# A change to a kernel

A Trainium2 kernel in raw Bass. Each change is traced through the code before it is run; then its result is given, and at the end why.

## The inputs

From the reference program:

~~~python
D_MODEL = 1024
BATCH = 1
SEQ = 256
DEPTH = 1
HG_HEADS = 4
HG_DK = 128
HG_DV = 128
HG_KEY_WIDTH = HG_HEADS * HG_DK
HG_WIDTH = HG_HEADS * HG_DV
HG_CHUNK = 64
MB_HEADS = 8
MB_DH = 64
MB_WIDTH = MB_HEADS * MB_DH
MB_BLOCK = 256
MB_TOPK = 3
MB_QCHUNK = 16
REL_BUCKETS = 32
REL_MAX_DIST = 128
N_GROUPS = 4
EXPERTS_PER_GROUP = 8
N_EXPERTS = N_GROUPS * EXPERTS_PER_GROUP
TOP_K = 2
EXPERT_HIDDEN = 512
MOE_BLOCK = 128
DN_ALPHA = (2.0 * DEPTH) ** 0.25
DN_BETA = (8.0 * DEPTH) ** -0.25
NORM_EPS = 1e-5
IN_SIZES = (HG_KEY_WIDTH, HG_KEY_WIDTH, HG_WIDTH, HG_WIDTH, MB_WIDTH, MB_WIDTH, MB_WIDTH, D_MODEL, D_MODEL)
IN_COLS = sum(IN_SIZES)
DEPTH_2 = 2
N_MIXERS = 4
N_META = 16
Q_BLOCK = 128
EPS = 1e-6
POOL_WINDOWS = (2, 4, 8, 16)
N_POOL_GROUPS = len(POOL_WINDOWS)
POOL_GROUP = D_MODEL // N_POOL_GROUPS
N_HEADS = 16
HEAD_DIM = D_MODEL // N_HEADS
MLA_HEADS = 16
MLA_Q_RANK = 384
MLA_KV_RANK = 256
MLA_NOPE = 64
MLA_ROPE = 32
MLA_V = 64
ROPE_THETA = 10000.0
def setup_inputs(seed=0):
    out = dict(first_inputs(seed))
    for name, value in second_inputs(seed + 1).items():
        if name != "x":
            out[name + "_2"] = value
    return out
def setup_inputs(seed=0):
    import zlib
    import numpy as np
    out = dict(_drawn_inputs(seed))
    spreads = {}
    factors = {'b_in': 3.787,
     'lb_logits': 5.752,
     'hg_norm_g': 3.24,
     'rel_bias': 3.893,
     'b_group': 4.096,
     'b_expert': 7.213,
     'ln2_b': 13.742,
     'norm_mix_2': 3.107,
     'norm_ffn_2': 3.443,
     'pool_scale_2': 3.699,
     'final_norm_2': 8.03}
    for name, (base, spread) in spreads.items():
        noise = np.random.default_rng([zlib.crc32(name.encode()), seed]).standard_normal(out[name].shape)
        drawn = base * np.exp(spread * noise) if base else spread * noise
        out[name] = __import__('jax').numpy.asarray(drawn.astype(out[name].dtype))
    for name, factor in factors.items():
        out[name] = (out[name] * factor).astype(out[name].dtype)
    return out
~~~

## The kernel

This version passes the check below. Parts that the changes do not touch are left out, as marked.

~~~python
import math
import numpy as np
import concourse.bass as bass
from concourse import mybir
F32 = mybir.dt.float32
F32R = mybir.dt.float32r
U32 = mybir.dt.uint32
I32 = mybir.dt.int32
ALU = mybir.AluOpType
ACT = mybir.ActivationFunctionType
AX = mybir.AxisListType.X
D = 1024
S = 256
NMETA = 16
L = S + NMETA
DFF = 2816
ALPHA = 2.0 ** 0.25
CAP = 64
KEEP = CAP
NE = 32
OVR = S - CAP
FAR = 1.0e6
BANDW = 416
POOLW = 4 * BANDW + 8 * L
HIDE = -(2.0 ** 99)
ATILES = ((0, 0, 256, 0), (128, 112, 144, 256), (256, 240, 16, 400))
AW = 416
CM = {}
# ... lines 29 to 33 left out
CMW = _at
PC = {}
# ... lines 36 to 39 left out
PCW = _at
def shape_constants():
    p = np.arange(128)
    cm = np.zeros((128, CMW), np.float32)
    def put(name, a):
        o, w = CM[name]
        cm[:, o:o + w] = a
# ... lines 47 to 52 left out
    for m in (64, 32, 16, 8, 4, 2, 1):
        same = (p[:, None] // (2 * m)) == (p[None, :] // (2 * m))
        masks.append(same & (p[:, None] % (2 * m) < m) & (p[None, :] % (2 * m) >= m))
    masks.append(np.eye(128, dtype=bool))
    put("masks", np.concatenate(masks, 1).astype(np.float32))
    put("iota", np.arange(256)[None, :])
# ... lines 59 to 86 left out
class Queue:
    def __init__(self, eng, sem):
        self.eng, self.sem, self.n, self.seen = eng, sem, 0, {}
    def wait(self, *tokens):
        for t in tokens:
            if t is not None and self.seen.get(t[0].name, 0) < t[1]:
                self.seen[t[0].name] = t[1]
                self.eng.wait_ge(t[0], t[1])
    def go(self, f):
        self.n += 1
        f(self.eng).then_inc(self.sem, 1)
        return self.sem, self.n
    def quiet(self, f):
        f(self.eng)
def build(nc, t, out):
    sems = []
    def sem(name):
        s = nc.alloc_semaphore(name)
        sems.append(s)
        return s
    pe, act, dve, pool, sp = (Queue(q, sem(n)) for q, n in (
        (nc.tensor, "s_pe"), (nc.scalar, "s_act"), (nc.vector, "s_dve"), (nc.gpsimd, "s_pool"), (nc.sync, "s_sp")))
    dma_count = {}
    def dma(q, dst, src, s, **kw):
        dma_count[s.name] = dma_count.get(s.name, 0) + 16
        q.quiet(lambda e: e.dma_start(dst, src, **kw).then_inc(s, 16))
        return s, dma_count[s.name]
    base = (nc.sbuf_base + 63) // 64 * 64
    KB = 1024
    def sb(name, cols, at, dt=F32, rows=128):
        return nc.alloc_sbuf_tensor_at(name, [rows, cols], dt, offset=base + at)
    def view(x, off, dims, p0=0, rows=128):
        a = x[:, :]
        w = a.ap[0][0]
        return bass.AP(tensor=a.tensor, offset=p0 * w + off, ap=[[w, rows]] + [list(v) for v in dims])
    PS = nc.alloc_psum_tensor("PS", [128, 4096], F32)
    def bank(b, off, *dims, p0=0, rows=128):
        return view(PS, 512 * b + off, dims, p0, rows)
    free = [None] * 8
    def mm(o, a, b, start, stop, last=False, **kw):
        f = lambda e: e.matmul(o, a, b, start=start, stop=stop, **kw)
        return pe.go(f) if last else pe.quiet(f)
    RN, HN = 6, 3
    raw = [sb(f"raw{i}", 2048, 8 * KB * i) for i in range(RN)]
# ... lines 131 to 137 left out
    def con(name, off=0, w=None, p0=0, rows=128):
        o, cw = CM[name]
        return view(cm, o + off, [[1, w or cw]], p0, rows)
    def par(name, i=0, w=1):
        return view(pc, PC[name][0] + i, [[1, w]])
    units = []
    def tcols(w, rows, c0, n):
        return w[rows[0]:rows[1], c0:c0 + n].rearrange("(c p) n -> p c n", p=128)
    win = t["w_in"]
    for nm in ("f", "q", "i", "mq", "mk", "mv", "g"):
        c0 = {"q": 0, "f": 512, "i": 1024, "g": 1536, "mq": 2048, "mk": 2560, "mv": 3072}[nm]
        for j in range(2):
            units.append((nm, j, tcols(win, (0, D), c0 + 256 * j, 256), 256, 8))
    for nm, c0 in (("ga", 3584), ("gb", 4608)):
        for j in range(4):
            units.append((nm, j, tcols(win, (0, D), c0 + 256 * j, 256), 256, 8))
    for nm in ("w_proj_a", "w_proj_b"):
        for j in range(2):
            units.append((nm, j, tcols(t[nm], (0, 512), 512 * j, 512), 512, 4))
    for j in range(4):
        units.append(("w_out", j, tcols(t["w_out"], (0, D), 256 * j, 256), 256, 8))
    def gu(e):
        for j in range(4):
            units.append(("gu", (e, j), tcols(t["w_gate_up"][e], (256 * j, 256 * j + 256), 0, 1024), 1024, 2))
    def dn(e):
        for j in range(2):
            units.append(("dn", (e, j), tcols(t["w_down"][e], (256 * j, 256 * j + 256), 0, 1024), 1024, 2))
    for e in range(NE):
        gu(e)
        if e:
            dn(e - 1)
    dn(NE - 1)
    def ffn_units(i):
        for f in range(11):
            units.append(("fg", (i, f), tcols(t["ffn_w_gate"][i], (0, D), 256 * f, 256), 256, 8))
            units.append(("fu", (i, f), tcols(t["ffn_w_up"][i], (0, D), 256 * f, 256), 256, 8))
        for c in range(4):
            for k in range(3):
                n = 8 if k < 2 else 6
                units.append(("fd", (i, c, k), tcols(t["ffn_w_down"][i], (1024 * k, 1024 * k + 128 * n), 256 * c, 256), 256, n))
    for g in range(4):
        units.append(("pw", g, tcols(t["pool_w"][g], (0, 256), 0, 256), 256, 2))
    ffn_units(0)
    for j in range(4):
        for i in range(3):
            units.append(("qkv", (i, j), tcols(t["sb_w_qkv"], (0, D), 1024 * i + 256 * j, 256), 256, 8))
    for j in range(4):
        units.append(("wo", j, tcols(t["sb_w_o"], (0, 768), 256 * j, 256), 256, 6))
    units.append(("wo", 4, tcols(t["sb_w_o"], (768, 1024), 0, 1024), 1024, 2))
    ffn_units(1)
    NU = len(units)
    s_raw = [sem(f"s_raw{i}") for i in range(RN)]
    loaded, hi_tok, lo_tok, used = {}, {}, {}, {}
    E0 = next(i for i, u in enumerate(units) if u[0] == "gu")
    EN = 5
    rbuf = lambda i: extra[i - E0] if E0 <= i < E0 + EN else raw[(i if i < E0 else i - EN) % RN]
    s_ex = [sem(f"s_ex{i}") for i in range(EN)]
    extra = {}
    def load(i):
        if i >= NU:
            return
        _, _, src, n, c = units[i]
        prev = i - RN - EN if E0 + EN <= i < E0 + EN + RN else i - RN
        if prev >= 0:
            sp.wait(hi_tok[prev], lo_tok[prev])
        loaded[i] = dma(sp, view(rbuf(i), 0, [[n, c], [1, n]]), src, s_raw[(i if i < E0 else i - EN) % RN])
    state = {"prepped": 0, "next": 0}
    def prep():
        i = state["prepped"]
        if i >= NU:
            return
        state["prepped"] += 1
        kind, _, _, n, c = units[i]
        r, h, l = (view(x, 0, [[1, n * c]]) for x in (rbuf(i), hi[i % HN], lo[i % HN]))
        hf = view(hi[i % HN], 0, [[1, n * c]]).bitcast(F32)
        act.wait(loaded[i], used.get(i - HN))
        hi_tok[i] = act.go(lambda e: e.copy(h, r))
        q = pool if kind == "dn" and units[i][1][1] == 0 or i in (E0 + 1, E0 + 2) else dve
        q.wait(loaded[i], hi_tok[i], used.get(i - HN))
        lo_tok[i] = q.go(lambda e: e.tensor_tensor(l, r, hf, ALU.subtract))
        if i < E0:
            load(i + RN if i + RN < E0 else i + RN + EN)
        elif i >= E0 + EN:
            load(i + RN)
    class Unit:
        pass
    def take(kind, tag, ahead=2):
        i = state["next"]
        state["next"] += 1
        assert units[i][0] == kind and units[i][1] == tag, (units[i][:2], kind, tag)
        while state["prepped"] <= min(i + ahead, NU - 1):
            prep()
        pe.wait(hi_tok[i], lo_tok[i])
        u = Unit()
        n = units[i][3]
        u.i = i
        u.h = lambda k, c0, w: view(hi[i % HN], n * k + c0, [[1, w]])
        u.l = lambda k, c0, w: view(lo[i % HN], n * k + c0, [[1, w]])
        return u
    def release(u, tok):
        used[u.i] = tok
    def stationary_w(u, o, m, ks, xh, xl, start=True, stop=True, need=None):
        for n, k in enumerate(ks):
            if need is not None:
                pe.wait(*need[k])
            a, b = start and n == 0, stop and n == len(ks) - 1
            mm(o, u.h(n, 128 * m, 128), xh(k), a, False)
            mm(o, u.h(n, 128 * m, 128), xl(k), False, False)
            tok = mm(o, u.l(n, 128 * m, 128), xh(k), False, b, last=(n == len(ks) - 1))
        return tok
    def moving_w(u, o, c0, w, ks, xh, xl, start=True, stop=True):
        for n, k in enumerate(ks):
            a, b = start and n == 0, stop and n == len(ks) - 1
            mm(o, xh(k), u.h(n, c0, w), a, False)
            mm(o, xl(k), u.h(n, c0, w), False, False)
            tok = mm(o, xh(k), u.l(n, c0, w), False, b, last=(n == len(ks) - 1))
        return tok
    at = A0
    def area(name, cols, dt=F32, rows=128):
        nonlocal at
        x = sb(name, cols, at, dt, rows)
        at += 4 * cols
        return x
    XH, XL = area("XH", 2048, F32R), area("XL", 2048, F32R)
    QT, BT, KT, VA, GT = (area(n, 1024) for n in ("QT", "BT", "KT", "VA", "GT"))
    MQ, MK, MV = (area(n, 1024) for n in ("MQ", "MK", "MV"))
    SGA, SGB = area("SGA", 2048), area("SGB", 2048)
    D0, D1 = area("D0", 1024), area("D1", 1024)
    at -= 4096
    SL = area("SL", 1024)
    QE, KE = area("QE", 1024), area("KE", 1024)
    AA0, AA1 = area("AA0", 1024), area("AA1", 512)
    TT = [area(f"TT{i}", 512) for i in range(2)]
    PT = area("PT", 768)
# ... lines 272 to 274 left out
    SCN = sb("SCN", 1024, A0 + 4 * (2048 * 2 + 1024 * 8 + 4096 + 1024))
# ... lines 276 to 279 left out
    d_tab = nc.dram_tensor("d_tab", (8, 384), F32).ap()
    d_o = nc.dram_tensor("d_o", (NE * OVR, D), F32).ap()
    d_y = nc.dram_tensor("d_y", (NE * CAP, D), F32).ap()
    s_x, s_c, s_p, s_r, s_scn, s_hot, s_xt = (sem(n) for n in ("s_x", "s_c", "s_p", "s_r", "s_scn", "s_hot", "s_xt"))
    s_x1 = sem("s_x1")
    tx = []
    for n in range(2):
        half = lambda x: view(x, 1024 * n, [[1, 1024]])
        tx.append(dma(act if n else sp, half(xraw), t["xT"][:, 1024 * n:1024 * n + 1024], (s_x, s_x1)[n]))
    load(0)
    load(1)
# ... lines 291 to 301 left out
    for n in range(2):
# ... lines 303 to 307 left out
        for k in range(4 * n, 4 * n + 4):
            xs_ready[k] = (txh, txl)
    prep()
    xh = lambda k: view(XH, 256 * k, [[1, 256]])
    xl = lambda k: view(XL, 256 * k, [[1, 256]])
# ... lines 313 to 330 left out
    LB, OLB = 24, 28
# ... lines 332 to 334 left out
    def project_t(nm, j, evac):
        b = nproj[0] % 3
        nproj[0] += 1
        u = take(nm, j)
        pe.wait(free[b])
        for m in range(2):
            tok = stationary_w(u, bank(b, 256 * m, [1, 256]), m, range(8), xh, xl, need=xs_ready)
        release(u, tok)
        free[b] = evac(b, tok)
    def project_n(nm, j, row, evac):
        b = nproj[0] % 3
        nproj[0] += 1
        u = take(nm, j)
        pe.wait(free[b], txh, txl, tr, tcm)
        for i in range(2):
            o = bank(b, 256 * i, [1, 256])
            mm(o, con("ones", p0=0, rows=1), view(rowp, row + 256 * j, [[1, 256]], rows=1), True, False)
            tok = moving_w(u, o, 0, 256, range(8), xht(i), xlt(i), start=False)
        release(u, tok)
        free[b] = evac(b, tok)
    fk = {}
    def evac_f(j):
        def f(b, tok):
            act.wait(tok, tp, nb)
            for m in range(2):
                h = 2 * j + m
                act.go(lambda e: e.activation(view(BT, 256 * h, [[1, 256]]), bank(b, 256 * m, [1, 256]), ACT.Sigmoid, bias=par("b_in", 4 + h)))
                r = act.go(lambda e: e.activation(view(KT, 256 * h, [[1, 256]]), bank(b, 256 * m, [1, 256]), ACT.Sigmoid, bias=sm(32 + h), scale=-1.0))
                dve.wait(r, tlb)
                fk["k", h] = dve.go(lambda e: e.tensor_scalar(view(KT, 256 * h, [[1, 256]]), view(KT, 256 * h, [[1, 256]]), sm(OLB + h), None, ALU.mult))
                fk["f", h] = dve.go(lambda e: e.tensor_scalar(view(BT, 256 * h, [[1, 256]]), view(BT, 256 * h, [[1, 256]]), sm(OLB + h), sm(LB + h), ALU.mult, ALU.add))
            return r
        return f
    def evac_act(dst, bcol, func, key):
        def f(b, tok):
            act.wait(tok, tp)
            for m in range(2):
                r = act.go(lambda e, m=m: e.activation(dst(m), bank(b, 256 * m, [1, 256]), func, bias=par("b_in", bcol + m)))
            fk[key] = r
            return r
        return f
    def evac_tok(dst, key):
        def f(b, tok):
            dve.wait(tok)
            r = dve.go(lambda e: e.tensor_copy(dst, bank(b, 0, [256, 2], [1, 256])))
            fk[key] = r
            return r
        return f
    project_t("f", 0, evac_f(0))
    project_t("f", 1, evac_f(1))
    s_tab = sem("s_tab")
    s_tt = [sem("s_tt0"), sem("s_tt1")]
    pe.wait(thot)
    tk = mm(bank(7, 0, [1, 384], rows=8), rbs[:, :], hot[:, :], True, True, last=True)
    dve.wait(tk)
    tk = dve.go(lambda e: e.tensor_copy(wtab[:, :], bank(7, 0, [1, 384], rows=8)))
# ... lines 391 to 393 left out
    def toeplitz(pair, q):
        return dma(q, view(TT[pair % 2], 0, [[256, 2], [1, 256]]),
                   bass.AP(tensor=d_tab.tensor, offset=768 * pair, ap=[[1, 128], [384, 2], [1, 256]]), s_tt[pair % 2])
# ... lines 397 to 400 left out
    DE = [D0, D1]
    LV = [128, 64, 32, 16, 8, 4, 2, 1, 0]
# ... lines 403 to 449 left out
    def level_s(n):
# ... lines 451 to 453 left out
        if m == 128:
            for h in range(4):
                r = mm(bank(3, 128 * h, [1, 128]), view(kx, 256 * h, [[1, 128]]), view(qx, 256 * h + 128, [[1, 128]]), True, True, last=(h == 3))
            dve.wait(r, lev["a"])
            free[3] = dve.go(lambda e: e.tensor_copy(view(AA0, 128, [[256, 4], [1, 128]]), bank(3, 0, [128, 4], [1, 128])))
        else:
            for i in range(2):
                for h in range(4):
                    r = mm(bank(3 + i, 128 * h, [1, 128]), view(kx, 256 * h + 128 * i, [[1, 128]]),
                           view(qx, 256 * h + 128 * i, [[1, 128]]), True, True, last=(h == 3))
                mask = view(cm, CM["masks"][0] + 128 * (n - 1), [[0, 4], [1, 128]]).bitcast(U32)
                o = view(AA0, 0, [[256, 4], [1, 128]]) if i == 0 else view(AA1, 0, [[128, 4], [1, 128]])
# ... lines 466 to 475 left out
    for nm, c0, dst in (("mq", 16, MQ), ("mk", 20, MK)):
        for j in range(2):
            work.append(lambda nm=nm, c0=c0, j=j, dst=dst: project_t(
                nm, j, evac_act(lambda m: view(dst, 256 * (2 * j + m), [[1, 256]]), c0 + 2 * j, ACT.Identity, (nm, j))))
    for j in range(2):
        work.append(lambda j=j: project_n("mv", j, 512, evac_tok(view(MV, 256 * j, [[512, 2], [1, 256]]), ("mv", j))))
    for j in range(2):
        work.append(lambda j=j: project_t("g", j, evac_act(lambda m: view(GT, 256 * (2 * j + m), [[1, 256]]), 12 + 2 * j, ACT.Silu, ("g", j))))
# ... lines 484 to 498 left out
    def gate(nm, j, c0, dst):
        project_t(nm, j, evac_act(lambda m: view(dst, 256 * (2 * j + m), [[1, 256]]), c0 + 2 * j, ACT.Sigmoid, (nm, j)))
    OT = sb("OT", 1024, A0 + 4 * (2048 * 2 + 1024 * 8 + 4096))
    SQ = QE
    OAH = sb("OAH", 1024, A0 + 4 * (2048 * 2), F32R)
    OAL = sb("OAL", 1024, A0 + 4 * (2048 * 2 + 1024), F32R)
    OBH = sb("OBH", 1024, A0 + 4 * (2048 * 2 + 2048), F32R)
    OBL = sb("OBL", 1024, A0 + 4 * (2048 * 2 + 3072), F32R)
# ... lines 507 to 613 left out
    def load_extra(n, off, *toks):
        extra[n] = sb(f"EX{n}", 2048, A0 + off * KB)
        _, _, src, w, c = units[E0 + n]
        sp.wait(*toks)
        loaded[E0 + n] = dma(sp, view(extra[n], 0, [[w, c], [1, w]]), src, s_ex[n])
    load_extra(0, 40, moba["hl"][1], moba["p"], moba["pv"])
# ... lines 620 to 622 left out
    MXH = sb("MXH", 2048, A0, F32R)
    MXL = sb("MXL", 2048, A0 + 8192, F32R)
# ... lines 625 to 658 left out
    LG = sb("LG", 1024, A0 + 56 * KB)
    LBT = sb("LBT", 1024, A0 + 60 * KB)
    s_ln, s_ln2 = sem("s_ln"), sem("s_ln2")
    def bcast_row(q, dst, src, s_ln):
        return dma(q, dst[:, :], bass.AP(tensor=src.tensor, offset=src.offset, ap=[[0, 128], [1, 1024]]), s_ln)
    load_extra(1, 48, *mix_need[3], *mix_need[7])
    WR = sb("WR", 288, A0 + 29 * KB)
# ... lines 666 to 693 left out
    RTR = sb("RTR", 1024, A0 + 24 * KB)
    ST = sb("ST", 64, A0 + 28 * KB)
    def layer_norm(i, xin, g, b, tok, tl, reads=None):
# ... lines 697 to 717 left out
    for i in range(2):
# ... lines 719 to 722 left out
        x1_tok.append(layer_norm(i, X1, LG, LBT, r, tln))
        prep()
    wout_done = used[state["next"] - 1]
    X1T = sb("X1T", 2048, A0 + 32 * KB)
    LT = sb("LT", 256, A0 + 30 * KB + 256, rows=36)
    lt_tok = []
    pe.wait(twr, free[4], tr)
    for i in range(2):
# ... lines 731 to 739 left out
        mm(o, view(rowp, 1024, [[1, 36]], rows=1), con("ones", rows=1), True, False)
        for k in range(8):
            r = mm(o, view(WR, 36 * k, [[1, 36]]), view(X1T, 256 * k + 128 * i, [[1, 128]]), False, k == 7, last=(k == 7))
        act.wait(r)
        lt_tok.append(act.go(lambda e: e.copy(view(LT, 128 * i, [[1, 128]], rows=36), o)))
        act.wait(wout_done)
        h, l, x = (view(y, 1024 * i, [[1, 1024]]) for y in (X1H, X1L, X1))
# ... lines 747 to 756 left out
    UI = sb("UI", 64, A0 + 28 * KB + 256, U32)
    OV, OD, OVM, MAXC = 680, 684, 688, 692
# ... lines 759 to 800 left out
    mm(bank(5, 64, [1, 32]), con("ones"), rt(OS, [1, 32]), True, False)
    r = mm(bank(5, 64, [1, 32]), con("ones"), rt(OS + 32, [1, 32]), False, True, last=True)
    GW = 700
    dve.wait(re)
# ... lines 805 to 827 left out
    DP = 694
# ... lines 829 to 849 left out
    XS = [sb(f"XS{i}", 4096, A0 + 41 * KB + 16 * KB * i, F32R) for i in range(2)]
    SS = [sb(f"SS{i}", 512, A0 + 73 * KB + 2 * KB * i, F32R) for i in range(2)]
    SF = sb("SF", 512, A0 + 29 * KB)
    DG = sb("DG", 8, A0 + 31 * KB)
    T1 = sb("T1", 1024, A0 + 77 * KB, rows=64)
    G1 = sb("G1", 1024, A0 + 81 * KB, rows=64)
    HM = sb("HM", 512, A0 + 85 * KB, rows=64)
    T2 = sb("T2", 1024, A0 + 87 * KB, rows=64)
    YY = [sb(f"YY{i}", 1024, A0 + 91 * KB + 4 * KB * i, rows=64) for i in range(2)]
    HT = [sb(f"HT{i}", 512, A0 + 32 * KB + 2 * KB * i, F32R) for i in range(2)]
    GB, DB, TB, SB_ = 0, 2, 4, (5, 6)
    xs_tok, xs_free, ss_free = {}, [None, None], [None, None]
    ex = {}
    def select(g):
        x = SS[g % 2]
        q = pool if g else dve
        q.wait(tdst, tcm, ss_free[g % 2], ex.get("dg"))
        r = q.go(lambda e: e.tensor_scalar(view(DG, 0, [[1, 4]]), rt(DST, [1, 4]), float(-256 * g), None, ALU.add))
        q.wait(r, ex.get("sf"))
        for i in range(2):
            rs = q.go(lambda e, i=i: e.tensor_scalar(view(SF, 256 * i, [[1, 256]]), con("iota"), view(DG, 2 * i, [[1, 1]]), None, ALU.is_equal))
            r2 = q.go(lambda e, i=i: e.tensor_scalar(view(x, 256 * i, [[1, 256]]), con("iota"), view(DG, 2 * i + 1, [[1, 1]]), None, ALU.is_equal))
        q.wait(r2)
        ex["dg"] = r2
        r = q.go(lambda e: e.tensor_tensor(x[:, :], x[:, :].bitcast(F32), SF[:, :], ALU.add))
        ex["sf"] = r
        ex["sel", g] = r
    def gather(g, ks):
        for k in ks:
            b = SB_[k % 2]
            pe.wait(ex["sel", g], tx1h, tx1l, free[b])
            for half, x in ((0, X1H), (1, X1L)):
                for i in range(2):
                    r = mm(bank(b, 256 * half, [1, 256]), view(x, 1024 * i + 128 * k, [[1, 128]]), view(SS[g % 2], 256 * i, [[1, 256]]),
                           i == 0, i == 1, last=(half == 1 and i == 1))
            act.wait(r, xs_free[g % 2])
            free[b] = act.go(lambda e, b=b, k=k: e.copy(view(XS[g % 2], 512 * k, [[64, 2], [128, 4], [1, 64]]), bank(b, 0, [256, 2], [64, 4], [1, 64])))
            xs_tok[g, k] = free[b]
            if k == 7:
                ss_free[g % 2] = r
                ex["last_gather"] = r
    def up(e):
        g = e // 4
        for j in range(4):
            u = take("gu", (e, j))
            if j == 0:
                pe.wait(free[GB], free[GB + 1])
            for kk in range(2):
                k = 2 * j + kk
                pe.wait(xs_tok[g, k])
                x = view(XS[g % 2], 512 * k + 128 * (e % 4), [[1, 128]])
                for c in range(2):
                    o = bank(GB + c, 0, [1, 512])
                    mm(o, x, u.h(kk, 512 * c, 512), k == 0, False)
                    tok = mm(o, x, u.l(kk, 512 * c, 512), False, k == 7, last=(kk == 1 and c == 1))
            release(u, tok)
        if e % 4 == 3:
            xs_free[g % 2] = tok
        act.wait(tok, ex.get("g1"))
        ra = act.go(lambda q: q.copy(T1[:, :], bank(GB, 0, [1, 1024], p0=64, rows=64)))
        dve.wait(ra, ex.get("hm"))
        r = dve.go(lambda q: q.tensor_tensor(G1[:, :], bank(GB, 0, [1, 1024], rows=64), T1[:, :], ALU.add))
        free[GB] = free[GB + 1] = ex["g1"] = r
        act.wait(r)
        r = act.go(lambda q: q.activation(view(T1, 0, [[1, 512]], rows=64), view(G1, 0, [[1, 512]], rows=64), ACT.Silu))
        dve.wait(r, ex.get("tr"))
        ex["hm"] = ex["g1"] = dve.go(lambda q: q.tensor_tensor(HM[:, :], view(T1, 0, [[1, 512]], rows=64), view(G1, 512, [[1, 512]], rows=64), ALU.mult))
    def turn(e):
        pe.wait(ex["hm"], free[TB])
        for k in range(4):
            f = lambda q, k=k: q.transpose(bank(TB, 64 * k, [1, 64]), view(HM, 128 * k, [[1, 128]], rows=64), con("ident", w=64, rows=64))
            r = pe.go(f) if k == 3 else pe.quiet(f)
        ex["tr"] = r
        x = HT[e % 2]
        act.wait(r, ex.get(("down", e - 2)))
        ra = act.go(lambda q: q.copy(view(x, 0, [[128, 4], [1, 64]]), bank(TB, 0, [64, 4], [1, 64])))
        dve.wait(ra, ex.get(("down", e - 2)))
        rb = dve.go(lambda q: q.tensor_tensor(view(x, 64, [[128, 4], [1, 64]]), bank(TB, 0, [64, 4], [1, 64]), view(x, 0, [[128, 4], [1, 64]]).bitcast(F32), ALU.subtract))
        free[TB] = rb
        ex["ht", e] = (ra, rb)
    s_y = [sem("s_y0"), sem("s_y1")]
    y_tok = {}
    def down(e):
        x = HT[e % 2]
        for j in range(2):
            u = take("dn", (e, j))
            if j == 0:
                pe.wait(free[DB], free[DB + 1], *ex["ht", e])
            for kk in range(2):
                k = 2 * j + kk
                for c in range(2):
                    o = bank(DB + c, 0, [1, 512])
                    s = view(x, 128 * k, [[1, 128]])
                    mm(o, s, u.h(kk, 512 * c, 512), k == 0, False)
                    tok = mm(o, s, u.l(kk, 512 * c, 512), False, k == 3, last=(kk == 1 and c == 1))
            release(u, tok)
        ex["down", e] = tok
        act.wait(tok, ex.get("t2"))
        ra = act.go(lambda q: q.copy(T2[:, :], bank(DB, 0, [1, 1024], p0=64, rows=64)))
        dve.wait(ra, y_tok.get(e - 2))
        y = YY[e % 2]
        r = dve.go(lambda q: q.tensor_tensor(y[:, :], bank(DB, 0, [1, 1024], rows=64), T2[:, :], ALU.add))
        free[DB] = free[DB + 1] = ex["t2"] = r
        pool.wait(r)
        y_tok[e] = dma(pool, d_y[CAP * e:CAP * (e + 1), :], y[:, :], s_y[e % 2])
    PM = sb("PM", POOLW, A0 + 41 * KB)
    LG2 = sb("LG2", 1024, A0 + 65 * KB)
    LB2 = sb("LB2", 1024, A0 + 69 * KB)
    MT = sb("MT", 1024, A0 + 81 * KB, rows=NMETA)
    s_pm, s_mt = sem("s_pm"), sem("s_mt")
    def load_pm(q, s_):
        return dma(q, PM[:, :], t["pool"], s_)
    def load_norm(q, s_):
        bcast_row(q, LG2, t["ln2_g"], s_)
        return bcast_row(q, LB2, t["ln2_b"], s_)
    def load_mt(q, s_):
        return dma(q, MT[:, :], t["meta"], s_)
    act.wait(*[free[4], rd])
    select(0)
    trow = row_numbers()
    gather(0, range(8))
    for e in range(NE):
        g = e // 4
        if e % 4 == 0 and g + 1 < 8:
            select(g + 1)
        up(e)
        if e:
            down(e - 1)
        if g + 1 < 8:
            gather(g + 1, (2 * (e % 4), 2 * (e % 4) + 1))
        turn(e)
        if e == NE - 4:
            act.wait(xs_free[0])
            tpm = load_pm(act, s_pm)
    act.wait(xs_free[1])
    tln2 = load_norm(act, s_ln2)
    down(NE - 1)
    act.wait(ex["g1"])
    tmt = load_mt(act, s_mt)
    RR = [sb(f"RR{i}", 1024, A0 + 4 * KB * i) for i in range(4)]
    s_g = [sem(f"s_g{i}") for i in range(4)]
    pool.wait(trow, y_tok[NE - 2], y_tok[NE - 1], ex["last_gather"], ex["t2"])
    rr_tok = []
    for n in range(4):
        pool.quiet(lambda e: e.indirect_dma_start(RR[n][:, :], None, d_y, bass.IndirectOffsetOnAxis(ap=view(UI, 32 + n, [[1, 1]]), axis=0)).then_inc(s_g[n], 16))
        rr_tok.append((s_g[n], 16))
    s_ov = [sem(f"s_ov_{n}") for n in ("pe", "act", "dve", "pool", "sp")]
    s_ore = sem("s_ore")
    s_ow, s_oy, s_og = sem("s_ow"), sem("s_oy"), [sem(f"s_og{i}") for i in range(4)]
    before = [(q.sem, q.n) for q in (pe, act, dve, pool)] + rr_tok + [tln2, tpm, tmt]
    engines = (nc.tensor, nc.scalar, nc.vector, nc.gpsimd, nc.sync)
    for q in (pe, act, dve, pool, sp):
        q.wait(trow)
    over = nc.values_load(view(flag, 0, [[1, 1]], rows=1).bitcast(I32), min_val=0, max_val=1)
    with nc.If(over > 0):
        ope, oact, odve, opool, osp = (Queue(q, x) for q, x in zip(engines, s_ov))
        for q in (ope, oact, odve, opool, osp):
            q.wait(*before)
        GUW = sb("GUW", 8192, A0 + 41 * KB)
        DNW = sb("DNW", 4096, A0 + 85 * KB)
        XG = sb("XG", 1536, A0 + 32 * KB)
        OS_ = sb("OS_", 384, A0 + 73 * KB)
        OT_ = sb("OT_", 512, A0 + 75 * KB)
        OG = sb("OG", 512, A0 + 38 * KB)
        OY = sb("OY", 512, A0 + 29 * KB)
        OX = sb("OX", 192, A0 + 31 * KB)
        nc.all_engine_barrier()
        with nc.Fori(0, NE) as ei:
            ope, oact, odve, opool, osp = (Queue(q, x) for q, x in zip(engines, s_ov))
            nd = [0]
            def odma(q, dst, src, s_, n):
                q.eng.dma_start(dst, src).then_inc(s_, 16)
                return s_, n
# ... lines 1023 to 1032 left out
            def omm(o, a, b, start, stop):
                return ope.go(lambda e: e.matmul(o, a, b, start=start, stop=stop))
# ... lines 1035 to 1079 left out
        n = 0
        nc.sync.wait_ge(odve.sem, odve.n)
        for dst, src in ((PM[:, :], t["pool"]), (MT[:, :], t["meta"])) + tuple(
                (x[:, :], bass.AP(tensor=y.tensor, offset=y.offset, ap=[[0, 128], [1, 1024]])) for x, y in ((LG2, t["ln2_g"]), (LB2, t["ln2_b"]))):
# ... lines 1084 to 1087 left out
    AX2 = sb("AX2", 2048, A0 + 57 * KB)
    XRH = sb("XRH", 2048, A0 + 85 * KB, F32R)
    XRL = sb("XRL", 2048, A0 + 93 * KB, F32R)
    MTH = sb("MTH", 1024, A0 + 73 * KB, F32R, rows=NMETA)
    MTL = sb("MTL", 1024, A0 + 77 * KB, F32R, rows=NMETA)
    PMR = sb("PMR", 4 * BANDW + 4 * L, A0 + 41 * KB, F32R)
    pmr = lambda off, w, rows=128: view(PMR, off, [[1, w]], rows=rows)
    SCR = sb("SCR", 1024, A0 + 89 * KB, rows=NMETA)
    HH = sb("HH", 8 * L, A0 + 32 * KB)
    HW = 4 * 8 * L
    act.wait(tx1l, xs_free[1])
    tax = act.go(lambda e: e.activation(AX2[:, :], X1[:, :], ACT.Copy, scale=ALPHA))
    act.wait(tpm)
    tpmr = act.go(lambda e: e.copy(PMR[:, :], view(PM, 0, [[1, 4 * BANDW + 4 * L]])))
    def token_rms(key, src, h, l, rows, tok, dead, scratch):
        c = 80 + 2 * key
        s1, s2 = (view(small, c + i, [[1, 1]], rows=rows) for i in range(2))
        act.wait(tok, *dead)
        r = act.go(lambda e: e.activation(scratch, src, ACT.Square, accum_out=s1))
        dve.wait(r)
        r = dve.go(lambda e: e.tensor_scalar(s2, s1, 1.0 / D, 1e-6, ALU.mult, ALU.add))
        dve.wait(r)
        r = dve.go(lambda e: e.reciprocal(s2, s2))
        act.wait(r)
        r = act.go(lambda e: e.activation(s2, s2, ACT.Sqrt))
        act.wait(r)
        rh = act.go(lambda e: e.activation(h, src, ACT.Copy, scale=s2))
        dve.wait(rh)
        return rh, dve.go(lambda e: e.scalar_tensor_tensor(l, src, s2, h.bitcast(F32), ALU.mult, ALU.subtract))
    mt_tok = token_rms(2, MT[:, :], MTH[:, :], MTL[:, :], NMETA, tmt, (ex["last_gather"], ex["g1"], ex["t2"], y_tok[NE - 1], y_tok[NE - 2]), SCR[:, :])
    x2_tok, xr_tok = [], {}
    for i in range(2):
        o = view(X1, 1024 * i, [[1, 1024]])
        dve.wait(rr_tok[2 * i], tw, tax)
        r = dve.go(lambda e, i=i: e.scalar_tensor_tensor(RR[2 * i][:, :], RR[2 * i][:, :], rt(W0 + i, [1, 1]), view(AX2, 1024 * i, [[1, 1024]]), ALU.mult, ALU.add))
        dve.wait(r, rr_tok[2 * i + 1])
        r = dve.go(lambda e, i=i, o=o: e.scalar_tensor_tensor(o, RR[2 * i + 1][:, :], rt(W1 + i, [1, 1]), RR[2 * i][:, :], ALU.mult, ALU.add))
        x2_tok.append(layer_norm(i, X1, LG2, LB2, r, tln2))
    for i in range(2):
        v = lambda x: view(x, 1024 * i, [[1, 1024]])
        xr_tok[i] = token_rms(i, v(X1), v(XRH), v(XRL), 128, x2_tok[i], (), v(AX2))
    AH = sb("AH", 8 * L + 128, A0, F32R)
    AL = sb("AL", 8 * L + 128, A0 + 9 * KB, F32R)
    RS = sb("RS", L, A0 + 18 * KB)
    SQ1 = sb("SQ1", L, A0 + 18 * KB + 1088)
    SQS = sb("SQS", L, A0 + 18 * KB + 2176)
    PF = sb("PF", 8 * L, A0 + 22 * KB)
    AM = sb("AM", 128 + AW, A0 + 22 * KB)
    FH = sb("FH", 22 * L, A0 + 41 * KB, F32R)
    FL = sb("FL", 22 * L, A0 + 41 * KB + 88 * L, F32R)
    F2 = [sb(f"F2{i}", 4 * L, A0 + 41 * KB + 2 * 88 * L + 16 * L * i) for i in range(2)]
    assert 41 * KB + 2 * 88 * L + 32 * L <= 102 * KB
    hc = lambda x, k, n=1: view(x, L * k, [[1, n * L]])
    tc = lambda x, k, q0=0: view(x, L * k + q0, [[1, L - q0]])
    s_m = sem("s_m")
    pool.wait(*x2_tok)
    pool.wait(ex["down", NE - 1])
    tmeta = dma(pool, view(HH, 0, [[L, 8], [1, NMETA]]), t["metaT"].rearrange("p (c n) -> p c n", c=8), s_m)
    hh_tok = [tmeta]
    for i in range(2):
        pe.wait(x2_tok[i])
# ... lines 1149 to 1153 left out
        free[2 * i] = free[2 * i + 1] = act.go(lambda e, i=i: e.copy(view(HH, NMETA + 128 * i, [[L, 8], [1, 128]]), bank(2 * i, 0, [128, 8], [1, 128])))
        hh_tok.append(free[2 * i])
    pooled = {}
    pe.wait(tpmr, *mt_tok)
    pe.wait(*xr_tok[0])
    pe.wait(*xr_tok[1])
    for k in range(8):
        g = k // 2
        b = (4 + k) % 8
        pe.wait(free[b])
        for n, (h, l, col, off, rows) in enumerate(((XRH, XRL, 0, BANDW * g + 128, 128), (XRH, XRL, 1024, BANDW * g, 128),
                                                    (MTH, MTL, 0, 4 * BANDW + L * g, NMETA))):
            for x in (h, l):
                r = mm(bank(b, 0, [1, L]), view(x, col + 128 * k, [[1, 128]], rows=rows), pmr(off, L, rows),
                       n == 0 and x is h, n == 2 and x is l, last=(n == 2 and x is l))
        dve.wait(r, *xr_tok[1])
        rp = dve.go(lambda e, k=k, b=b, g=g: e.scalar_tensor_tensor(hc(PF, k), bank(b, 0, [1, L]), par("nm", k), view(PM, 4 * BANDW + 4 * L + L * g, [[1, L]]),
                                                                    ALU.mult, ALU.mult))
        free[b] = rp
        if k % 2:
            act.wait(rp)
            rh = act.go(lambda e, k=k: e.copy(hc(AH, k - 1, 2), hc(PF, k - 1, 2)))
            dve.wait(rh)
            rl = dve.go(lambda e, k=k: e.tensor_tensor(hc(AL, k - 1, 2), hc(PF, k - 1, 2), hc(AH, k - 1, 2).bitcast(F32), ALU.subtract))
            pooled[g] = (rh, rl)
    dve.go(lambda e: e.memset(view(AH, 8 * L, [[1, 128]]).bitcast(F32), 0.0))
    ttail = dve.go(lambda e: e.memset(view(AL, 8 * L, [[1, 128]]).bitcast(F32), 0.0))
    ah, al = (lambda k: hc(AH, k)), (lambda k: hc(AL, k))
    class Norm:
        def __init__(self, gname, gi, afree, q0=0, half=True):
            self.g, self.gi, self.afree, self.q0, self.half = gname, gi, afree, q0, half
            self.need = {}
            self.sq = None
        def chunk(self, k, tok):
            q0 = self.q0
            g = par(self.g, self.gi + k)
            act.wait(tok, *self.afree)
            dve.wait(*self.afree)
            if self.half:
                rh = act.go(lambda e: e.activation(tc(AH, k, q0), tc(HH, k, q0), ACT.Copy, scale=g))
                dve.wait(rh)
                rl = dve.go(lambda e: e.scalar_tensor_tensor(tc(AL, k, q0), tc(HH, k, q0), g, tc(AH, k, q0).bitcast(F32), ALU.mult, ALU.subtract))
                self.need[k] = (rh, rl)
            else:
                self.need[k] = (act.go(lambda e: e.activation(tc(FO, k, q0), tc(HH, k, q0), ACT.Copy, scale=g)),)
            pool.wait(tok, self.sq, ss["mm"])
            x = SQS if self.sq is None else SQ1
            r = pool.go(lambda e: e.tensor_tensor(tc(x, 0, q0), tc(HH, k, q0), tc(HH, k, q0), ALU.mult))
            if x is SQ1:
                pool.wait(r)
                r = pool.go(lambda e: e.tensor_tensor(tc(SQS, 0, q0), tc(SQS, 0, q0), tc(SQ1, 0, q0), ALU.add))
            self.sq = r
        def factors(self, b):
            q0 = self.q0
            pe.wait(self.sq, free[b])
            ss["mm"] = r = mm(bank(b, 0, [1, L - q0]), con("ones"), tc(SQS, 0, q0), True, True, last=True)
            dve.wait(r)
            r = dve.go(lambda e: e.tensor_scalar(tc(RS, 0, q0), bank(b, 0, [1, L - q0]), 1.0 / D, 1e-6, ALU.mult, ALU.add))
            free[b] = r
            dve.wait(r)
            r = dve.go(lambda e: e.reciprocal(tc(RS, 0, q0), tc(RS, 0, q0)))
            act.wait(r)
            self.rs = act.go(lambda e: e.activation(tc(RS, 0, q0), tc(RS, 0, q0), ACT.Sqrt))
            return self.rs
        def columns(self, b, tiles, col):
            pe.wait(self.sq, free[b])
            for n, (p0, w) in enumerate(tiles):
                r = mm(bank(b, n, [1, 1], rows=w), view(SQS, p0, [[1, w]]), con("ones", w=1), True, True, last=True)
            ss["mm"] = r
            for n, (p0, w) in enumerate(tiles):
                v = view(small, col + n, [[1, 1]], rows=w)
                dve.wait(r)
                free[b] = x = dve.go(lambda e: e.tensor_scalar(v, bank(b, n, [1, 1], rows=w), 1.0 / D, 1e-6, ALU.mult, ALU.add))
                dve.wait(x)
                x = dve.go(lambda e: e.reciprocal(v, v))
                act.wait(x)
                x = act.go(lambda e: e.activation(v, v, ACT.Sqrt))
            return x
    ss = {"mm": None}
    nxt = Norm("nf", 0, ())
    hn = {}
    for g in range(4):
        u = take("pw", g)
        pe.wait(*pooled[g])
        for m in range(2):
            k = 2 * g + m
            b = k % 4
            pe.wait(free[b])
            tok = stationary_w(u, bank(b, 0, [1, L]), m, range(2), lambda k: hc(AH, 2 * g + k), lambda k: hc(AL, 2 * g + k))
            dve.wait(tok, *hh_tok)
            r = dve.go(lambda e, k=k, b=b: e.scalar_tensor_tensor(hc(HH, k), bank(b, 0, [1, L]), par("ps", k), hc(HH, k), ALU.mult, ALU.add))
            free[b] = hn[k] = r
        nxt.afree = (tok,)
        for k in (2 * g, 2 * g + 1):
            nxt.chunk(k, hn[k])
        release(u, tok)
    def ffn(i, cur, nxt, q0, tiles=None):
        w = L - q0
        fh = {}
        for f in range(11):
            bb = 4 * (f % 2)
            for which, nm in enumerate(("fg", "fu")):
                u = take(nm, (i, f))
                for m in range(2):
                    b = (bb + 2 * which + m) % 8
                    pe.wait(free[b])
                    tok = stationary_w(u, bank(b, 0, [1, w]), m, range(8), lambda k: tc(AH, k, q0), lambda k: tc(AL, k, q0), need=cur.need)
                release(u, tok)
                if which == 0:
                    gtok = tok
                    if f == 0:
                        cur.factors(7)
            x = F2[f % 2]
            pair = lambda b: bank(b, 0, [512, 2], [1, w])
            rs = view(RS, q0, [[0, 2], [1, w]])
            xa, xb = (view(x, 2 * L * n, [[w, 2], [1, w]]) for n in range(2))
            flat = view(x, 0, [[1, 2 * w]])
            dve.wait(gtok, cur.rs, fh.get(f - 2))
            r = dve.go(lambda e, xa=xa, bb=bb: e.tensor_tensor(xa, pair(bb), rs, ALU.mult))
            free[bb] = free[bb + 1] = r
            act.wait(r)
            r1 = act.go(lambda e, xa=xa: e.activation(xa, xa, ACT.Silu))
            dve.wait(tok)
            r = dve.go(lambda e, xb=xb, bb=bb: e.tensor_tensor(xb, pair(bb + 2), rs, ALU.mult))
            free[bb + 2] = free[bb + 3] = r
            dve.wait(r, r1)
            r = dve.go(lambda e, xa=xa, xb=xb: e.tensor_tensor(xa, xa, xb, ALU.mult))
            act.wait(r)
            rh = act.go(lambda e, flat=flat, f=f: e.copy(view(FH, 2 * w * f, [[1, 2 * w]]), flat))
            dve.wait(rh)
            rl = dve.go(lambda e, flat=flat, f=f: e.tensor_tensor(view(FL, 2 * w * f, [[1, 2 * w]]), flat, view(FH, 2 * w * f, [[1, 2 * w]]).bitcast(F32), ALU.subtract))
            fh[f] = rl
        nxt.afree = (tok,)
        for c in range(4):
            b0 = 2 * (c % 2)
            for k3 in range(3):
                u = take("fd", (i, c, k3))
                n = 8 if k3 < 2 else 6
                for m in range(2):
                    if k3 == 0:
                        pe.wait(free[b0 + m])
                    tok = stationary_w(u, bank(b0 + m, 0, [1, w]), m, range(8 * k3, 8 * k3 + n), lambda k: view(FH, w * k, [[1, w]]),
                                       lambda k: view(FL, w * k, [[1, w]]), start=(k3 == 0), stop=(k3 == 2), need={k: (fh[k // 2],) for k in range(22)})
                    if k3 == 2:
                        k = 2 * c + m
                        dve.wait(tok)
                        r = dve.go(lambda e, k=k, b=b0 + m: e.tensor_tensor(tc(HH, k, q0), bank(b, 0, [1, w]), tc(HH, k, q0), ALU.add))
                        free[b0 + m] = r
                        nxt.chunk(k, r)
                release(u, tok)
        return tok
    s_am = sem("s_am")
    act.wait(*pooled[3])
    tam = dma(act, AM[:, :], t["am"], s_am)
    AMR = sb("AMR", 128 + AW, A0 + 22 * KB, F32R)
# ... lines 1309 to 1315 left out
    EE = [sb(f"EE{i}", 2 * AW, A0 + 73 * KB + 8 * AW * i) for i in range(2)]
    PP = [sb(f"PP{i}", 2 * AW, A0 + 73 * KB + 8 * AW * (2 + i)) for i in range(2)]
# ... lines 1318 to 1324 left out
    PB_ = (6, 7)
    def qkv_unit(i, j):
        u = take("qkv", (i, j))
        if i < 2:
            q0, w = (NMETA, S) if i == 0 else (0, L)
            for m in range(2):
                pe.wait(free[PB_[m]])
                tok = stationary_w(u, bank(PB_[m], 0, [1, w]), m, range(8), lambda k: tc(AH, k, q0), lambda k: tc(AL, k, q0), need=cur.need)
            if i == 0 and j == 0:
                cur.factors(5)
                cur.rc = cur.columns(4, ((0, 128), (128, 128), (256, 16)), 96)
# ... lines 1336 to 1340 left out
        else:
            for n in range(3):
                b = PB_[(n + j) % 2]
                pe.wait(free[b], ttail)
                tok = moving_w(u, bank(b, 0, [1, 256]), 0, 256, range(8), lambda k: view(AH, L * k + 128 * n, [[1, 128]]),
                               lambda k: view(AL, L * k + 128 * n, [[1, 128]]))
                act.wait(tok, cur.rc, pe_f)
                rows = 128 if n < 2 else 16
# ... lines 1349 to 1351 left out
            qk[i, j] = r
        release(u, tok)
    att, o_tok = {}, {}
    two = lambda x: view(x, 0, [[AW, 2], [1, AW]])
    def att_scores(g):
# ... lines 1357 to 1360 left out
        for w in range(2):
            for k0, q0, n, c in ATILES:
                r = mm(bank(b + w, c, [1, n]), view(K2, 384 * g + k0, [[1, 128]], 64 * w, 64), view(Q2, S * g + q0, [[1, n]], 64 * w, 64),
                       False, True, last=(w == 1 and c == 400), skip_group_check=True)
        E, P, z = EE[g % 2], PP[g % 2], bank(b, 0, [512, 2], [1, AW])
        act.wait(r, att.get(("pv", g - 2)), att.get(("sp", g - 2)))
        r = act.go(lambda e: e.activation(two(E), z, ACT.Abs))
        act.wait(r)
# ... lines 1369 to 1371 left out
        dve.wait(r, att.get(("r", g - 2)))
        att["sp", g] = dve.go(lambda e: e.scalar_tensor_tensor(two(P), z, 0.0, two(E), ALU.max, ALU.add))
    def att_decay(g):
        b = 2 * (g % 2)
        P = PP[g % 2]
        pe.wait(att["sp", g])
        kw = dict(skip_group_check=True)
        for w in range(2):
# ... lines 1380 to 1384 left out
            mm(o(256, 160), con("trineg"), x(256, 160), False, True, **kw)
            r = mm(o(384, 16), con("negones"), x(400, 16), False, True, last=True, **kw)
        att["r", g] = r
        act.wait(r, att["sp", g])
        free[b] = free[b + 1] = att["a", g] = act.go(lambda e: e.activation(two(EE[g % 2]), bank(b, 0, [512, 2], [1, AW]), ACT.Exp))
    def att_out(g):
        bo = 4 + g % 2
        A = EE[g % 2]
        pe.wait(att["a", g], qk[2, g // 2], free[bo])
        for w in range(2):
            for n, (k0, q0, wd, c) in enumerate(ATILES):
                rows = 128 if n < 2 else 16
                r = mm(bank(bo, q0, [1, wd], p0=64 * w, rows=64), view(V2, 1024 * n + 64 * (2 * g + w), [[1, 64]], rows=rows),
                       view(A, AW * w + c, [[1, wd]], rows=rows), n == 0, n == 2, last=(w == 1 and n == 2))
        att["pv", g] = r
        act.wait(r, pe_f)
# ... lines 1401 to 1405 left out
    def wo_unit(j):
        u = take("wo", j)
        ks = range(6) if j < 4 else range(6, 8)
        for m in range(2 if j < 4 else 8):
            b = PB_[m] if j < 4 else (6, 7, 4, 5)[m % 4]
            k = 2 * j + m if j < 4 else m
            pe.wait(free[b])
            tok = stationary_w(u, bank(b, 0, [1, S]), m, ks, lambda k: view(OH2, S * k, [[1, S]]), lambda k: view(OL2, S * k, [[1, S]]), need=o_tok)
            dve.wait(tok, att.get(("wo", k)))
            free[b] = r = att["wo", k] = dve.go(lambda e: e.tensor_tensor(tc(HH, k, NMETA), bank(b, 0, [1, S]), tc(HH, k, NMETA), ALU.add))
            if j == 4:
                nxt.chunk(k, r)
        release(u, tok)
    for i in range(3):
        qkv_unit(i, 0)
    for j in range(4):
# ... lines 1422 to 1432 left out
        if j == 2:
            nxt.afree = (used[state["next"] - 1],)
    wo_unit(3)
    wo_unit(4)
    cur, nxt = nxt, Norm("fn", 0, (), NMETA, half=False)
    FO = sb("FO", 8 * L, A0)
    pe_f = ffn(1, cur, nxt, NMETA)
    OUTB = sb("OUTB", 2048, A0 + 22 * KB)
    s_o = [sem(f"s_o{i}") for i in range(4)]
    fin = []
    for i in range(2):
        pe.wait(free[4 + 2 * i], free[5 + 2 * i])
    for k in range(8):
        pe.wait(*nxt.need[k])
        for i in range(2):
            f = lambda e, k=k, i=i: e.transpose(bank(4 + 2 * i, 128 * k, [1, 128]), view(FO, L * k + NMETA + 128 * i, [[1, 128]]), con("ident"))
            r = pe.go(f) if k == 7 and i == 1 else pe.quiet(f)
    rc = nxt.columns(0, ((NMETA, 128), (NMETA + 128, 128)), 100)
    for n in range(4):
# ... lines 1452 to 1455 left out
        x = q.go(f)
        sp.wait(x)
        fin.append(dma(sp, out[0, 128 * i:128 * (i + 1), 512 * c:512 * c + 512], o, s_o[n]))
    sp.wait(*fin)
    sp.wait(ttab, y_tok[NE - 1], y_tok[NE - 2])
    assert state["next"] == NU
def layout(inputs):
    g = {k: np.ascontiguousarray(np.asarray(v)) for k, v in inputs.items()}
# ... lines 1464 to 1466 left out
    a = {
# ... lines 1468 to 1478 left out
        "w_gate_up": g["w_gate_up"][0], "w_down": g["w_down"][0],
        "pool_w": g["pool_w_2"][0], "sb_w_qkv": g["sb_w_qkv_2"][0], "sb_w_o": g["sb_w_o_2"][0],
        "ffn_w_gate": g["ffn_w_gate_2"], "ffn_w_up": g["ffn_w_up_2"], "ffn_w_down": g["ffn_w_down_2"],
    }
    return {k: np.ascontiguousarray(v) for k, v in a.items()}
def kernel(**inputs):
    import concourse.bacc as _bacc
    from concourse.bass_utils import run_bass_kernel_spmd as _run
    nc = _bacc.Bacc("TRN2", target_bir_lowering=False, num_devices=1)
    arrays, args = {}, {}
    for name, a in layout(inputs).items():
        arrays[f"in_{name}_dram"] = a
        args[name] = nc.dram_tensor(f"in_{name}_dram", a.shape, mybir.dt.from_np(a.dtype), kind="ExternalInput").ap()
    out = nc.dram_tensor("out_0_dram", (1, S, D), F32, kind="ExternalOutput").ap()
    build(nc, args, out)
    r = _run(nc, [arrays], core_ids=[0])
    return r.results[0]["out_0_dram"]
~~~

## The check

Each version is built for the chip and then run in the instruction-level simulator with its race detector on. The run must end, and the outputs must be finite and agree with the reference within bounds. A version can fail by a data race, a semaphore race, a deadlock, NaN or inf, wrong values, a read of memory that it has not written, or a refusal by the build. The simulator fills memory that was never written with NaN and refuses most reads of bytes that still belong to an earlier tile.

## Change 1, to the kernel above

~~~diff
--- before.py
+++ after.py
@@ -175,8 +175,7 @@
             for k in range(3):
                 n = 8 if k < 2 else 6
                 units.append(("fd", (i, c, k), tcols(t["ffn_w_down"][i], (1024 * k, 1024 * k + 128 * n), 256 * c, 256), 256, n))
-    for g in range(4):
-        units.append(("pw", g, tcols(t["pool_w"][g], (0, 256), 0, 256), 256, 2))
+    units.append(("pw", 0, t["pool_w"].rearrange("g (c p) n -> p (g c) n", p=128), 256, 8))
     ffn_units(0)
     for j in range(4):
         for i in range(3):
@@ -192,11 +191,15 @@
     EN = 5
     rbuf = lambda i: extra[i - E0] if E0 <= i < E0 + EN else raw[(i if i < E0 else i - EN) % RN]
     s_ex = [sem(f"s_ex{i}") for i in range(EN)]
+    P0 = next(i for i, u in enumerate(units) if u[0] == "pw")
+    s_g = [sem(f"s_g{i}") for i in range(4)]
     extra = {}
     def load(i):
         if i >= NU:
             return
         _, _, src, n, c = units[i]
+        if i == P0:
+            sp.wait((s_g[3], 16))
         prev = i - RN - EN if E0 + EN <= i < E0 + EN + RN else i - RN
         if prev >= 0:
             sp.wait(hi_tok[prev], lo_tok[prev])
@@ -212,7 +215,7 @@
         hf = view(hi[i % HN], 0, [[1, n * c]]).bitcast(F32)
         act.wait(loaded[i], used.get(i - HN))
         hi_tok[i] = act.go(lambda e: e.copy(h, r))
-        q = pool if kind == "dn" and units[i][1][1] == 0 or i in (E0 + 1, E0 + 2) else dve
+        q = pool if kind == "dn" and units[i][1][1] == 0 or i in (E0 + 1, E0 + 2, P0, P0 + 1, P0 + 2) else dve
         q.wait(loaded[i], hi_tok[i], used.get(i - HN))
         lo_tok[i] = q.go(lambda e: e.tensor_tensor(l, r, hf, ALU.subtract))
         if i < E0:
@@ -225,7 +228,7 @@
         i = state["next"]
         state["next"] += 1
         assert units[i][0] == kind and units[i][1] == tag, (units[i][:2], kind, tag)
-        while state["prepped"] <= min(i + ahead, NU - 1):
+        while state["prepped"] <= min(i + ahead, NU - 1 if i >= P0 else P0 - 1):
             prep()
         pe.wait(hi_tok[i], lo_tok[i])
         u = Unit()
@@ -970,13 +973,13 @@
     gather(0, range(8))
     for e in range(NE):
         g = e // 4
+        up(e)
         if e % 4 == 0 and g + 1 < 8:
             select(g + 1)
-        up(e)
         if e:
             down(e - 1)
         if g + 1 < 8:
-            gather(g + 1, (2 * (e % 4), 2 * (e % 4) + 1))
+            gather(g + 1, ((), (0, 1, 2), (3, 4, 5), (6, 7))[e % 4])
         turn(e)
         if e == NE - 4:
             act.wait(xs_free[0])
@@ -987,7 +990,6 @@
     act.wait(ex["g1"])
     tmt = load_mt(act, s_mt)
     RR = [sb(f"RR{i}", 1024, A0 + 4 * KB * i) for i in range(4)]
-    s_g = [sem(f"s_g{i}") for i in range(4)]
     pool.wait(trow, y_tok[NE - 2], y_tok[NE - 1], ex["last_gather"], ex["t2"])
     rr_tok = []
     for n in range(4):
@@ -1115,6 +1117,8 @@
         dve.wait(rh)
         return rh, dve.go(lambda e: e.scalar_tensor_tensor(l, src, s2, h.bitcast(F32), ALU.mult, ALU.subtract))
     mt_tok = token_rms(2, MT[:, :], MTH[:, :], MTL[:, :], NMETA, tmt, (ex["last_gather"], ex["g1"], ex["t2"], y_tok[NE - 1], y_tok[NE - 2]), SCR[:, :])
+    for _ in range(3):
+        prep()
     x2_tok, xr_tok = [], {}
     for i in range(2):
         o = view(X1, 1024 * i, [[1, 1024]])
@@ -1232,21 +1236,25 @@
     ss = {"mm": None}
     nxt = Norm("nf", 0, ())
     hn = {}
+    u = take("pw", 0, ahead=1)
     for g in range(4):
-        u = take("pw", g)
         pe.wait(*pooled[g])
         for m in range(2):
             k = 2 * g + m
             b = k % 4
             pe.wait(free[b])
-            tok = stationary_w(u, bank(b, 0, [1, L]), m, range(2), lambda k: hc(AH, 2 * g + k), lambda k: hc(AL, 2 * g + k))
+            for c in range(2):
+                w = 256 * (2 * g + c) + 128 * m
+                mm(bank(b, 0, [1, L]), u.h(0, w, 128), hc(AH, 2 * g + c), c == 0, False)
+                mm(bank(b, 0, [1, L]), u.h(0, w, 128), hc(AL, 2 * g + c), False, False)
+                tok = mm(bank(b, 0, [1, L]), u.l(0, w, 128), hc(AH, 2 * g + c), False, c == 1, last=(c == 1))
             dve.wait(tok, *hh_tok)
             r = dve.go(lambda e, k=k, b=b: e.scalar_tensor_tensor(hc(HH, k), bank(b, 0, [1, L]), par("ps", k), hc(HH, k), ALU.mult, ALU.add))
             free[b] = hn[k] = r
         nxt.afree = (tok,)
         for k in (2 * g, 2 * g + 1):
             nxt.chunk(k, hn[k])
-        release(u, tok)
+    release(u, tok)
     def ffn(i, cur, nxt, q0, tiles=None):
         w = L - q0
         fh = {}
~~~

### Trace

1. Hunks in order.
- `units`: four `pw` units (n=256, c=2) become one (n=256, c=8); `NU` falls by 3 and later units shift in `raw[(i-EN)%6]`.
- `P0` is new; `s_g` is allocated earlier; `load(P0)` gains an SP wait on `(s_g[3], 16)`.
- `prep`: the low parts of P0, P0+1 and P0+2 go to Pool.
- `take`: look-ahead is capped at P0-1 while `i < P0`.
- MoE loop: `select(g+1)` moves after `up(e)`; gather chunks become (), 0-2, 3-5, 6-7 (SS, XS, banks 5 and 6).
- The later `s_g` allocation is removed.
- Three `prep()` calls follow `mt_tok`.
- The pool projection takes one unit, with explicit matmuls on banks 0-3 and one `release` after the loop.

2. The new source. `pool_w` is indexed by g with (256, 256) slices. In `"g (c p) n -> p (g c) n"`, p has step 256, c has step 32768 and g has step 65536 = 2*32768. So (g c) is one regular dimension of 8, and the pattern is 128 x 8 x 256. The destination is `view(rbuf(i), 0, [[256, 8], [1, 256]])`, 2048 columns, exactly the width of `raw`. The `fg` units have the same size and shape, so hi and lo hold it too.

3. Does the SP wait close a cycle? `prep(P0-6)` calls `load(P0)`. Loads P0-5..P0-1 were issued by earlier preps, so they stand ahead of the wait on SP. `s_g[3]` is raised by the fourth indirect DMA, after Pool waits on `trow`, `y_tok[30]`, `y_tok[31]`, `last_gather` and `t2`. Those need units only up to P0-1 = dn(31,1), already loaded. The remaining question is whether ACT or Pool blocks on P0 before the gather. The cap in `take` stops preps at P0-1, and the explicit preps come after the indirect DMAs in program order. No cycle.

4. SP behind the wait: prep(P0-5)..prep(P0-1) append loads P0+1..P0+5. Their waits are `hi_tok` and `lo_tok` of P0-5..P0-1, all produced by the MoE tail. SP then reaches `q.wait(trow)` and the `If`. The branch waits on `before`, which holds engine counts and `rr_tok`; none needs `loaded[P0]`. `tpm`, `tln2` and `tmt` are on the ACT queue, not behind SP. Closed.

5. Semaphore race on `s_g[3]`? One DMA adds 16 to it. The DMA page of the Trainium skill says full 16 means landed; no second DMA shares this semaphore in the printed lines, so 16 has one meaning. An added waiter changes no count. The `s_g` list is created once, before `load` can be called.

6. State at the three preps. `take` of dn(31,1) has i = P0-1; the loop runs while prepped <= P0-1 and leaves prepped = P0. The preps then handle P0, P0+1, P0+2. Their `used.get(i - 3)` keys are P0-3 = dn(30,1), P0-2 = dn(31,0), P0-1 = dn(31,1), all released by `down(30)` and `down(31)`. So each hi/lo overwrite waits for the PE reader. The high copy runs on ACT after `loaded[i]`; Pool waits on load and high token. Pool operands are SBUF only, with the same subtraction into F32R that dn units use.

7. Reuse of raw: prep(P0) calls `load(P0+6)`, prev = P0, which waits on ACT's `hi_tok[P0]` and Pool's `lo_tok[P0]`. Both readers are covered despite the engine change. P0+7 and P0+8 are alike. At the wrap, `s_raw` shares its slot index with `raw`, and the previous count was consumed before the new DMA.

8. Pool order after the preps: `pool.wait(*x2_tok)`, then the `metaT` DMA. Could ACT stall on `loaded[P0+2]` while Pool or DVE owes something to that load? The load depends only on SP's earlier waits and the gather DMA, both already issued by then. `x2_tok` follows ACT. No loop. Inside layer_norm the lines are left out, but its position relative to the preps only puts it later on the same queues.

9. MoE loop, e=0: `up(0)` uses XS[0], filled by `gather(0, range(8))`; then `select(1)` on Pool writes SS[1]; gather(1, ()) does nothing. e=1: chunks 0,1,2, with `ex["sel",1]` set. e=2: 3,4,5. e=3: `up(3)` sets `xs_free[0]`, then 6,7, and k=7 sets `ss_free[1]`. `up(4)` finds all eight `xs_tok[1,k]`.

10. Middle trip, e=4: `select(2)` waits `ss_free[0]`, set by gather(0) k=7. `gather(2)` at e=5 waits `xs_free[0]`, from `up(3)`. Moving `select` later cannot expose a buffer: SS[1] and XS[1] are written later than before, after the extra-buffer preps inside `up(0)`. The positions of EX2..EX4 are left out, but the movement is in the safe direction.

11. Banks: k%2 alternates 5,6,5 | 6,5,6 | 5,6, each behind `free[b]`. A PE write and ACT read on one bank stay ordered, as the Trainium skill's PSUM page demands. Last trips: group 7 is gathered at e=25..27. At e=28 `load_pm` writes 41-56 KB behind `xs_free[0]` from `up(27)`; group 7 reads XS[1] from 57 KB. Disjoint.

12. DG and SF across selects: `ex["dg"]` and `ex["sf"]` still precede each overwrite. `rt(DST)` is last read at e=28-4=24, well before later reuse.

13. Projection operands. `u.h(0, w, 128)` is offset w = 256*(2g+c)+128m. For g=3, c=1, m=1 that is 1920, ending at 2048, in bounds. Chunk 2g+c holds rows 128c..128c+127 of group g, matched with `hc(AH, 2g+c)`. High*high, high*low, low*high are the same three products in the same order; start only at c=0 first, stop at c=1 last, where the token is taken.

14. Removed takes: their waits were hi/lo tokens of the four units. `take("pw", 0, ahead=1)` waits for both tokens of P0, and it covers all eight chunks. No prep happens in it, since prepped = P0+3 > P0+1. `nxt.afree=(tok,)` still guards overwrites of AH and AL for chunks 2g and 2g+1, which later groups do not read.

15. Next take, fg(0,0), i=P0+1: it preps P0+3 into hi[P0%3]. Is the pw reader recorded? `release(u, tok)` runs after the loop and before `ffn`, and its tok is the last PE matmul of g=3, m=1. Closed. The final assertion `next == NU` holds: one unit taken, three fewer listed.

16. Build-scope `c` and `w` are now assigned in the loop; the printed lambdas using these names take them from their own functions. Unseen lines are not judged.

17. No fault was found. The riskiest new dependence is SP's wait on `s_g[3]`, closed by the `take` cap at `P0 - 1`; the riskiest access is the hi/lo reuse at P0+3, closed by `release(u, tok)`. The forecast is a pass.

Verdict before the run: it passes the check (chance of passing: 88 in 100).

### Result

The version passed the check.

## Why change 1 passed

A near version deadlocked:

~~~text
DeadlockException: Deadlock detected!
simulate(): machine quiescent with 38 timeline(s) still parked — deadlock:
  core 0 I-7551: parked on SemWait { wait: SyncWait { sync_type: semaphore, id: 119, ant_name: Some("s_g3"), wait_mode: sem_ge_imm, wait_value: Some(16), wait_reg: None }, receive_overhead_ns: 0 }
  core 0 I-7691: parked on SemWait { wait: SyncWait { sync_type: semaphore, id: 106, ant_name: Some("s_raw1"), wait_mode: sem_ge_imm, wait_value: Some(592), wait_reg: None }, receive_overhead_ns: 8 }
[cut]
~~~

From that version to this one:

~~~diff
--- before.py
+++ after.py
@@ -229,5 +229,5 @@
         state["next"] += 1
         assert units[i][0] == kind and units[i][1] == tag, (units[i][:2], kind, tag)
-        while state["prepped"] <= min(i + ahead, NU - 1):
+        while state["prepped"] <= min(i + ahead, NU - 1 if i >= P0 else P0 - 1):
             prep()
         pe.wait(hi_tok[i], lo_tok[i])
~~~

The place that could most easily break is `sp.wait((s_g[3], 16))` in `load(P0)`. The load then needs the fourth indirect gather, and Pool issues that only after `y_tok[NE - 1]` and `ex["t2"]`, both from `down(NE - 1)`.

The cap `NU - 1 if i >= P0 else P0 - 1` keeps `prep(P0)` out of every earlier `take`. The first `prep(P0)` is then the explicit call after `mt_tok`, behind the gathers in program order.

Without the cap, `take` for dn(31,0), unit P0-2, runs `prep(P0)`. Its `act.wait(loaded[i], ...)` then precedes the ACT copy into `T2` inside `down(31)`. Pool, which makes the low part of P0, gets its own `q.wait(loaded[i], ...)` there, ahead of its DMA for `y_tok[NE - 1]` and of the gathers. ACT and Pool wait for the load, SP waits for `s_g[3]`, and the gather that raises it stands later on Pool and also needs the ACT copy.

The message fits. One wait is `s_g3` at 16, the new SP line. The other is `s_raw1` at 592. From the code E0 = 30, P0 = 222 and (222-5)%6 = 1. Slot 1 has 5 loads below E0 and 32 from unit 36 through 222, so 37*16 = 592, exactly `loaded[P0]`. The message names no engine; the wait at 592 can be that of ACT or of Pool, since both wait for `loaded[P0]` in `prep(P0)`. The deciding rule, that a queue's wait blocks its later instructions, is met in the code and shown by the message.

The trace in hindsight. The forecast was right. Step 3 decided it: it asked whether ACT or Pool could block on P0 before the gather, and closed that with the cap in `take`. Step 6 confirmed `prepped = P0` after the last MoE unit.

Recounted: steps 7, 11, 13 and 15, including 15 KiB for `PM` and offset 1920 ending at 2048.

Step 8 rested on the left-out lines of `layer_norm`, and step 10 on the unprinted places of EX2 to EX4. The pass settles both doubts for the simulator only; no chip run is shown.

To carry over. When a prefetch load is made to wait on a late event, find every look-ahead that can place a consumer's wait for that load on an engine whose later work produces the event. Here the check is which `take` first reaches `prep(P0)`.
